# A change to a kernel

A Trainium2 kernel in raw Bass. Each change is traced through the code before it is run; then its result is given, and at the end why.

## The inputs

From the reference program:

~~~python
D_MODEL = 2048
BATCH = 1
SEQ = 512
DEPTH = 1
D_MIX = D_MODEL
WIDTH_A = D_MIX // 2
WIDTH_B = D_MIX - WIDTH_A
CHUNK = 128
HEADS_A = 8
DH_A = WIDTH_A // HEADS_A
HEADS_B = 16
DH_B = WIDTH_B // HEADS_B
Q_BLOCK = 128
EPS = 1e-6
SPLIT_SIZES = (WIDTH_A, WIDTH_A, WIDTH_A, WIDTH_B, WIDTH_B, WIDTH_B, WIDTH_B, HEADS_B)
D_IN = sum(SPLIT_SIZES)
DEPTH_2 = 2
GRID_W = 64
CTX_LEN = 256
GLA_HEADS = 4
GLA_DK = 256
GLA_DV = 256
GLA_KEY_W = GLA_HEADS * GLA_DK
GLA_VAL_W = GLA_HEADS * GLA_DV
GLA_GATE_RANK = 16
GLA_TAU = 16.0
GLA_CHUNK = 64
CONV_W = D_MODEL // 2
CONV_K = 3
POOL_W = D_MODEL
POOL_WINDOWS = (2, 4, 8, 16)
POOL_GROUP = POOL_W // len(POOL_WINDOWS)
E_SIZES = (GLA_KEY_W, GLA_VAL_W, GLA_GATE_RANK, GLA_GATE_RANK, GLA_KEY_W, GLA_VAL_W,
           CONV_W, CONV_W, CONV_W, CONV_W)
E_IN = sum(E_SIZES)
E_STATE_COLS = GLA_KEY_W + GLA_VAL_W + 2 * GLA_GATE_RANK
E_MIX = GLA_VAL_W + CONV_W
O_IN = 2 * POOL_W
LN_EPS = 1e-5
_drawn_inputs = setup_inputs
def setup_inputs(seed=0):
    out = dict(first_inputs(seed))
    for name, value in second_inputs(seed + 1).items():
        if name != "x":
            out[name + "_2"] = value
    return out
def setup_inputs(seed=0):
    import zlib
    import numpy as np
    out = dict(_drawn_inputs(seed))
    spreads = {}
    factors = {'b_ada': 4.917,
     'ln_v_b': 8.0,
     'ctx_2': 8.0,
     'c_ctx_2': 8.0,
     'b_ada_2': 6.424,
     'w_gate_f_2': 8.0,
     'b_gate_f_2': 8.0,
     'w_gate_b_2': 8.0,
     'b_gate_b_2': 8.0,
     'gla_norm_w_2': 47.913,
     'pool_scale_2': 46.305}
    for name, (base, spread) in spreads.items():
        noise = np.random.default_rng([zlib.crc32(name.encode()), seed]).standard_normal(out[name].shape)
        drawn = base * np.exp(spread * noise) if base else spread * noise
        out[name] = jnp.asarray(drawn.astype(out[name].dtype))
    for name, factor in factors.items():
        out[name] = (out[name] * factor).astype(out[name].dtype)
    return out
~~~

## The kernel

This version passes the check below. Parts that the changes do not touch are left out, as marked.

~~~python
import numpy as np
import concourse.bass as bass
from concourse import mybir
P = 128
D = 2048
S = 512
SC = 256
KT = D // P
GC = 512
NT = S // P
NTC = SC // P
EPS, LN_EPS = 1e-6, 1e-5
ALPHA = float(np.float32(4.0 ** 0.25))
TAU = 16.0
HEADS_A, HEADS_B, DH_B = 8, 16, 64
# ... lines 16 to 22 left out
def plan():
    g = []
    def add(name, w, col, n, mode, operand, kt=KT, tile0=0, tok=S, width=GC):
# ... lines 26 to 56 left out
    kc = 0
# ... lines 58 to 62 left out
    hosts = [("f", 0), ("q", 0), ("q", 1), ("k", 0), ("k", 1), ("v", 0), ("v", 1), ("gb", 0), ("gb", 1),
             ("wo1", 0), ("wo1", 1), ("wo1", 2), ("wo1", 3), ("ck", 1), ("cv", 0), ("ek", 1), ("eq", 0), ("eq", 1),
             ("ev", 0), ("ev", 1), ("egb", 1), ("wo2", 0), ("wo2", 1), ("wo2", 2), ("wo2", 3),
             ("xp", 1), ("xp", 2), ("xp", 3)]
    for x in g:
        if (x["name"], x["i"]) in hosts:
            x["part"] = 8 + hosts.index((x["name"], x["i"]))
    return g, first, total
GROUPS, FIRST, CHUNKS = plan()
DVE_EVAC = ("wo1", "wo2", "wo3", "xp", "pool")
N_START = 8
VEC = {}
# ... lines 75 to 82 left out
T_CROSS, T_TAKEN, T_OUT = 5, 1, 2
T_HEAD = T_ENTER + T_LOGIT + T_DIAGONAL
assert T_HEAD + sum(T_LEVEL) + T_CROSS + T_TAKEN + T_OUT == 2 * KT
assert KT in [T_HEAD + sum(T_LEVEL[:n + 1]) for n in range(len(LEVELS))]
# ... lines 87 to 92 stand in the diff
def k_tile(g, t):
    return WO2_TILES[t] if g["name"] == "wo2" else g["tile0"] + t
def split_behind(n, t):
    g = GROUPS[n]
# ... lines 97 to 109 left out
def early(n):
    if n and GROUPS[n - 1]["operand"] == GROUPS[n]["operand"] or GROUPS[n]["name"] in ("cr", "pool"):
# ... lines 112 to 120 left out
TMP = 0
AT_X_TOK, AT_START, AT_WS_RAW = 0, 8192, 16384
AT_RSTD_X, AT_PARK = 6144, 6656
START_RING, SLABS, SLAB = 6, 4, 4
# ... lines 125 to 129 left out
AT_CTOK, AT_KC, AT_VC, AT_RC, AT_WGC = 8704, 8704, 10752, 12800, 13056
# ... lines 131 to 138 left out
class Build:
    def __init__(self, nc, A, out):
# ... lines 141 to 144 left out
        self.op_hi = sb("op_hi", [P, KT, S], f32r)
        self.op_lo = sb("op_lo", [P, KT, S], f32r)
# ... lines 147 to 155 left out
        self.mod = sb("mod", [P, 144 + 32])
# ... lines 157 to 160 left out
        self.ps = nc.alloc_psum_tensor("ps", [P, 8, GC], f32)
# ... lines 162 to 170 left out
        self.c_sp = nc.dram_tensor("conv_spill", (P, 2 * GLA_HEADS, 4 * S), f32, kind="Internal").ap()
        self.sems = {}
        self.bank_free = [self.sem("even_banks_free"), self.sem("odd_banks_free")]
# ... lines 174 to 177 left out
    def at(self, word, *shape):
        n = 1
        for k in shape:
            n *= k
        assert word + n <= ARENA, (word, shape)
        v = self.arena[:, word:word + n]
        if len(shape) == 2:
            v = v.rearrange("p (a b) -> p a b", a=shape[0])
        if len(shape) == 3:
            v = v.rearrange("p (a b c) -> p a b c", a=shape[0], b=shape[1])
        return v
    def sem(self, name):
        if name not in self.sems:
            self.sems[name] = self.nc.alloc_semaphore(name)
        return self.sems[name]
    def weight(self, g):
        name, _, part = g["w"].partition(".")
# ... lines 195 to 204 left out
def ordinal(n):
    return sum(x["part"] is not None for x in GROUPS[:n])
# ... lines 207 to 211 left out
def sync_program(B, sp):
    A, sem, at = B.A, B.sem, B.at
# ... lines 214 to 234 left out
            sp.wait_ge(sem("part_tile"), 2 * (m - START_RING) + 2)
# ... lines 236 to 247 left out
        first = k_tile(g, 2 * m) - g["tile0"]
# ... lines 249 to 251 left out
    def modulation(n, m):
        part, o = GROUPS[n]["part"], ordinal(n)
# ... lines 254 to 261 left out
            sp.wait_ge(sem("part_tile"), KT * o + 2 * m - 2)
# ... lines 263 to 265 left out
        before = n and GROUPS[n - 1]["part"] is not None
# ... lines 267 to 321 left out
    def beside_store(k, i):
        sp.wait_ge(sem("beside_left"), i * 8 + (4 * k + 8))
        rows = B.c_sp[:, 2 * i + k, :] if isinstance(i, int) else \
            B.c_sp[:, bass.ds(i * 2 + k, 1), :].rearrange("p o w -> p (o w)")
        sp.dma_start(rows, B.a_raw[:, :, :, :].rearrange("p a b c -> p (a b c)")).then_inc(sem("beside_stored"), 16)
    def head_turn(i):
        g = GROUPS[FIRST["beside"]]
        for m in range(KT):
# ... lines 330 to 332 left out
            cols = slice(col, col + GC) if isinstance(i, int) else bass.ds(i * 2 * GC + col, GC)
# ... lines 334 to 367 left out
    for n, name in enumerate(names):
# ... lines 369 to 386 left out
        if name == "f":
            sp.wait_ge(sem("op_tile"), KT)
            sp.wait_ge(sem("va_used"), 4 * SLABS)
            for r, v in enumerate(("ln_v_g", "ln_v_b")):
                sp.dma_start(at(TMP, 2, 1024)[:, r, :], A[v].to_broadcast([P, 1024])).then_inc(sem("ln_rows_in"), 16)
        if name == "q" and g["i"] == 0:
            sp.wait_ge(sem("f_summed"), 1)
            sp.dma_start(B.f_sp, B.arena[96:112, AT_F:AT_F + S]).then_inc(sem("f_spilled"), 16)
            sp.wait_ge(sem("f_spilled"), 16)
            for b in range(NT):
                sp.dma_start(at(AT_FQ, NT, HEADS_B)[:, b, :],
# ... lines 398 to 404 stand in the diff
            gate_weights(B, sp, at(AT_WGC, 2, 1024), slice(0, 1024), sem("ctx_gates_in"))
    for j in range(4):
        sp.wait_ge(sem("out_rows"), j + 1)
        cols = slice(j * GC, (j + 1) * GC)
        sp.dma_start(B.out[0].rearrange("(t p) d -> p t d", p=P)[:, :, cols], at(AT_OUT, NT, D)[:, :, cols])\
            .then_inc(sem("out_done"), 16)
    sp.wait_ge(sem("out_done"), 64)
def gate_weights(B, sp, dst, cols, signal):
    for d, (w, b) in enumerate((("w_gate_f_2", "b_gate_f_2"), ("w_gate_b_2", "b_gate_b_2"))):
        sp.dma_start(dst[16 * d:16 * d + 16, d, :], B.A[w][0][:, cols]).then_inc(signal, 16)
        sp.dma_start(dst[32:33, d, :], B.A[b][0:1, cols]).then_inc(signal, 16)
N_ROW_LOADS = 12
LAG = 3
def pool_program(B, pool):
    nc, sem, at = B.nc, B.sem, B.at
# ... lines 420 to 427 left out
    n = FIRST["wo1"]
    pool.wait_ge(B.bank_free[n % 2], n // 2 + 1)
# ... lines 430 to 440 left out
def row_loads(B, act):
    A, sem = B.A, B.sem
    rows = B.Y[:, 15, :].rearrange("p (r c) -> p r c", c=P)
    loads = 0
    def vector(name, src):
        nonlocal loads
        k, n = VEC[name], src.shape[0]
        while n:
            r, q = divmod(k, P)
            m = min(n, P - q)
            act.dma_start(rows[q:q + m, r, :], src[0:m, :]).then_inc(sem("rows_in"), 16)
# ... lines 452 to 469 left out
def scalar_program(B, act):
    nc, sem, at, ps, Y = B.nc, B.sem, B.at, B.ps, B.Y
    ACT = mybir.ActivationFunctionType
    f32 = mybir.dt.float32
    Act = nc.scalar.activation
    def high_tile(c, width):
# ... lines 476 to 478 left out
        if c >= RING:
            act.wait_ge(sem("w_used"), c - RING + 1)
        Act(B.w_hi[:, c % RING, 0:width], B.w_raw[:, raw, c % 2, 0:width], ACT.Copy).then_inc(sem("hi_done"), 1)
    def step(n, t):
        c, k, width = GROUPS[n]["kc"], GROUPS[n]["kt"], GROUPS[n]["width"]
        after = GROUPS[n + 1]["width"] if n + 1 < len(GROUPS) else 0
# ... lines 485 to 488 left out
    def ahead(n):
        c, k, width = GROUPS[n]["kc"], GROUPS[n]["kt"], GROUPS[n]["width"]
        after = GROUPS[n + 1]["width"] if n + 1 < len(GROUPS) else 0
        if k == KT and after == width and not early(n) and not split_behind(n, 0) \
                and GROUPS[n]["name"] not in ("wo1", "ck", "cv", "wo2", "wo3"):
            with act.Fori(0, 2) as r:
                for t in range(c + 4, c + 12):
# ... lines 496 to 498 left out
                    act.wait_ge(sem("w_used"), r * 8 + (t - RING + 1))
                    Act(B.w_hi[:, t % RING, 0:width], B.w_raw[:, raw, t % 2, 0:width],
                        ACT.Copy).then_inc(sem("hi_done"), 1)
# ... lines 502 to 508 left out
    def split_beside(n, t):
        g = GROUPS[n]
        for operand, k in split_behind(n, t):
# ... lines 512 to 519 left out
            if g["name"] == "pool" and t == 0:
                act.wait_ge(B.bank_free[(n - 1) % 2], (n - 1) // 2 + 1)
            high_operand(k)
    def high_operand(k):
        Act(B.op_hi[:, k, :], Y[:, k, :], ACT.Copy).then_inc(sem("op_high"), 1)
# ... lines 525 to 532 left out
            high_tile(GROUPS[n]["kc"] + 4 + t, GC)
# ... lines 534 to 539 left out
    def split_hi(operand, src, tok=S, tiles=KT, ready=None):
        if operand:
            last = max(x["kc"] + x["kt"] for x in GROUPS if x["operand"] == operand - 1)
            act.wait_ge(sem("w_used"), last)
        for t in range(tiles):
# ... lines 545 to 550 stand in the diff
            return at(TMP, 4, S)[:, t % 4, 0:tok]
        split_hi(operand, src, tok)
    def norm():
        sqr = at(AT_SQ, 2, 2048)
        for j in range(4):
# ... lines 556 to 564 left out
        Act(r, r, ACT.Exp, scale=-0.5).then_inc(sem("deviation"), 1)
    def stream_squares(n, t):
        g = GROUPS[n]
        if not (g["name"] == "wo1" and g["i"] and t == 3 or g["name"] == "cr" and t == 0):
            return
        j = n - 1 - FIRST["wo1"]
        act.wait_ge(B.bank_free[(n - 1) % 2], (n - 1) // 2 + 1)
        if j:
            act.wait_ge(sem("stream_squares_added"), j)
        Act(at(AT_SQ, 2048), Y[:, 4 * j:4 * j + 4, :].rearrange("p a b -> p (a b)"),
            ACT.Square).then_inc(sem("stream_squared"), 1)
# ... lines 576 to 581 stand in the diff
            act.wait_ge(sem("variance"), 2)
            Act(at(AT_RSTD, S), at(AT_RSTD, S), ACT.Ln)
        if place == ("ck", 0, 3):
            nc.scalar.drain()
            Act(at(AT_RSTD, S), at(AT_RSTD, S), ACT.Exp, scale=-0.5).then_inc(sem("deviation"), 1)
        for d, at_tile in enumerate((5, 13)):
            if place == ("ck", 0, at_tile):
# ... lines 589 to 591 left out
            if place == ("ck", 0, at_tile + 1):
                nc.scalar.drain()
                Act(tc[:, d, :], tc[:, d, :], ACT.Exp, scale=-1.0)
            if place == ("ck", 0, at_tile + 2):
                nc.scalar.drain()
                Act(tc[:, d, :], tc[:, d, :], ACT.Ln, bias=1.0).then_inc(sem("ctx_log"), 1)
        for d, at_tile in enumerate((7, 11)):
            if place == ("ck", 1, at_tile):
                act.wait_ge(sem("ctx_sums"), d + 1)
                act.wait_ge(sem("ctx_gates"), d + 1)
                Act(pair(d, 0), context_banks(ps, 0), ACT.Exp, scale=1.0 / TAU)
                Act(pair(d, 1), context_banks(ps, 1), ACT.Exp, scale=1.0 / TAU).then_inc(sem("ctx_decays"), 1)
        if g["name"] == "cv" and not g["i"] and t in (1, 4, 7, 10):
            j = t // 3
            act.wait_ge(sem("normed"), j + 1)
            for k in range(4 * j, 4 * j + 4):
                scale = B.vec[:, VEC["final_g"] + k:VEC["final_g"] + k + 1]
# ... lines 609 to 611 left out
        if place == ("cv", 1, 9):
            act.wait_ge(sem("ctx_states"), 1)
            Act(states[:, 0:2, :], ps[:, 0:2, :], ACT.Copy)
            Act(states[:, 2:4, :], ps[:, 6:8, :], ACT.Copy).then_inc(sem("states_out"), 1)
        if place == ("ek", 0, 12):
            act.wait_ge(sem("ctx_states"), 2)
            Act(states[:, 4:8, :], ps[:, 4:8, :], ACT.Copy).then_inc(sem("states_out"), 1)
# ... lines 619 to 633 left out
    def deviation(k):
        act.wait_ge(sem("variance"), k + 3)
        r = at(AT_RSTD, S)
        Act(r, r, ACT.Ln, bias=B.eps[:, 0:1])
        nc.scalar.drain()
        Act(r, r, ACT.Exp, scale=-0.5).then_inc(sem("deviation"), 1)
# ... lines 640 to 642 left out
    def normed_operand():
        n = first_use(5)
        act.wait_ge(sem("w_used"), GROUPS[n]["kc"])
        for t in range(KT):
            act.wait_ge(sem("tile_normed"), t + 1)
            if t >= 4:
                act.wait_ge(sem("op_tile"), KT * 5 + t - 3)
# ... lines 650 to 652 left out
            Act(B.op_hi[:, t, :], x, ACT.Copy).then_inc(sem("op_high"), 1)
# ... lines 654 to 667 left out
    for t in range(KT):
        act.wait_ge(sem("turned"), t + 1)
        Act(Y[:, t, :], ps[:, 1 + t % 4, :], ACT.Copy).then_inc(sem("x_turned"), 1)
    norm()
    for slab in range(SLABS):
        for t in range(SLAB):
            k = SLAB * slab + t
            act.wait_ge(sem("modulated"), k + 1)
            Act(B.op_hi[:, k, :], slab_input(B, slab)[:, t, :], ACT.Copy).then_inc(sem("op_high"), 1)
    for c in range(4):
        high_tile(c, GROUPS[FIRST["f"]]["width"])
    for n, g in enumerate(GROUPS):
# ... lines 680 to 689 left out
        if name == "va":
            va = at(AT_VA, NT, 1024)[:, :, i * GC:(i + 1) * GC]
            if i == 0:
                act.wait_ge(sem("va_used"), 4 * (SLABS - 1) + 2)
                Act(va, ps[:, 0:4, :], ACT.Gelu).then_inc(B.bank_free[0], 1)
            else:
# ... lines 696 to 698 left out
                Act(va[:, 3, :], at(AT_PARK, S), ACT.Gelu).then_inc(B.bank_free[1], 1)
# ... lines 700 to 704 left out
        bank = 4 * (n % 2)
        free = B.bank_free[n % 2]
        if name not in DVE_EVAC:
            act.wait_ge(sem("w_used"), g["kc"] + g["kt"])
        banks = ps[:, bank:bank + 4, :]
        if name == "f":
# ... lines 711 to 713 left out
            Act(f, ps[96:112, bank, :], ACT.Identity, bias=B.bf[96:112, :]).then_inc(free, 1)
# ... lines 715 to 717 left out
            Act(f2, f2, ACT.Exp, scale=-1.0)
            nc.scalar.drain()
            Act(f2, f2, ACT.Ln, bias=1.0).then_inc(sem("f_log"), 1)
            act.wait_ge(sem("value_variance"), 1)
            Act(B.small[:, 0:4], B.small[:, 0:4], ACT.Sqrt).then_inc(sem("value_deviation"), 1)
        if name == "q":
            if i == 0:
                act.wait_ge(sem("spilled"), 16)
            Act(Y[:, 8 + 4 * i:12 + 4 * i, :], banks, ACT.Copy, scale=DH_B ** -0.5).then_inc(free, 1)
        if name == "k":
            Act(at(AT_K, 8, S)[:, 4 * i:4 * i + 4, :], banks, ACT.Copy).then_inc(free, 1)
        if name == "v":
            Act(at(AT_V, NT, 1024)[:, :, i * GC:(i + 1) * GC], banks, ACT.Copy).then_inc(free, 1)
# ... lines 731 to 734 left out
        if name in TMP_USERS:
            act.wait_ge(sem("tmp_free"), tmp_uses(n) + 1)
            Act(at(TMP, 4, S), banks, ACT.Silu).then_inc(sem("tmp_full"), 1)
            nc.scalar.drain().then_inc(free, 1)
        if name == "gb" and i == 1:
# ... lines 740 to 746 stand in the diff
            Act(at(AT_KC, NTC, 1024)[:, :, i * GC:(i + 1) * GC], ps[:, bank:bank + 2, :], ACT.Copy).then_inc(free, 1)
        if name == "cv":
            Act(at(AT_VC, NTC, 1024)[:, :, i * GC:(i + 1) * GC], ps[:, bank:bank + 2, :], ACT.Copy).then_inc(free, 1)
            if i == 1:
                from_mod(3)
        if name == "r":
            act.wait_ge(sem("gates_cleared"), 2)
            Act(B.arena[0:32, AT_RT:AT_RT + S], ps[0:32, bank, :], ACT.Copy).then_inc(free, 1)
        if name == "ek":
            act.wait_ge(sem("spilled"), 80)
            Act(Y[:, 4 * i:4 * i + 4, :], banks, ACT.Copy).then_inc(free, 1)
        if name == "eq":
            Act(Y[:, 8 + 4 * i:12 + 4 * i, :], banks, ACT.Copy, scale=DK ** -0.5).then_inc(free, 1)
        if name == "ev":
            Act(at(AT_VE, NT, 1024)[:, :, i * GC:(i + 1) * GC], banks, ACT.Copy).then_inc(free, 1)
# ... lines 762 to 792 left out
def modulated(operand):
    return MOD_OPERANDS[operand]
UNITS = NT * HEADS_B
def attention_scalar(B, act):
    nc, sem, at, ps, Y = B.nc, B.sem, B.at, B.ps, B.Y
    ACT = mybir.ActivationFunctionType
    Act = nc.scalar.activation
    logit, p_t = at(AT_LOGIT, 2, S), at(AT_PT, 2, S)
    kc = GROUPS[FIRST["ua"]]["kc"]
# ... lines 802 to 804 left out
    def high_to(tiles):
        nonlocal made
        while made < tiles:
# ... lines 808 to 810 left out
            act.wait_ge(sem("w_used"), c - RING + 1)
            Act(B.w_hi[:, c % RING, :], B.w_raw[:, c // 2 % RAW, c % 2, :], ACT.Copy).then_inc(sem("hi_done"), 1)
            made += 1
    def pair_out(q):
        act.wait_ge(sem("o_turned"), q + 3)
        Act(Y[:, 8 + q, :], ps[:, 6, :], ACT.Copy).then_inc(sem("o_taken"), 1)
    for u in range(UNITS + 1):
# ... lines 818 to 830 left out
        if u % 16 == 15:
            turn = u // 16
            act.wait_ge(sem("w_used"), kc + KT * (turn + 1))
# ... lines 834 to 844 left out
def gla_scalar(B, act):
    nc, sem, at, ps, Y = B.nc, B.sem, B.at, B.ps, B.Y
    ACT = mybir.ActivationFunctionType
    Act = nc.scalar.activation
# ... lines 849 to 852 left out
    kc = GROUPS[first]["kc"]
# ... lines 854 to 856 left out
    act.wait_ge(sem("part_tile"), KT * ordinal(first))
    with act.Fori(0, GLA_HEADS) as i:
        made = 4
        def high_to(tiles):
            nonlocal made
            while made < tiles:
# ... lines 863 to 865 left out
                act.wait_ge(sem("w_used"), i * 32 + (c - RING + 1))
                Act(B.w_hi[:, c % RING, :], B.w_raw[:, c // 2 % RAW, c % 2, :], ACT.Copy).then_inc(sem("hi_done"), 1)
                made += 1
        def leave(k):
            act.wait_ge(sem("w_used"), i * 32 + (kc + KT * (k + 1)))
            act.wait_ge(sem("beside_stored"), i * 32 + 16 * (k + 1))
            out = B.a_raw[:, :, :, :].rearrange("p a b c -> p (a b) c")
            for b in range(4):
                Act(out[:, b, :], ps[:, b, :], ACT.Copy).then_inc(sem("beside_left"), 1)
# ... lines 875 to 878 left out
        Act(M[:, 1, :, :], Y[:, bass.ds(i * 2 + 8, 2), :], ACT.Copy).then_inc(sem("head_staged"), 1)
# ... lines 880 to 883 left out
        Act(tmp, tmp, ACT.Exp, scale=-1.0)
        high_to(6)
        nc.scalar.drain()
        Act(tmp, tmp, ACT.Ln, bias=1.0).then_inc(sem("g_log"), 1)
        high_to(9)
        act.wait_ge(sem("totals"), i + 1)
        Act(B.small[:, 16:32], tot, ACT.Exp, scale=1.0 / TAU).then_inc(sem("block_decays"), 1)
        for n in range(len(LEVELS)):
            act.wait_ge(sem("distances"), i * len(LEVELS) + n + 1)
            x = level_buffer(B, n).rearrange("p w a s -> p (w a s)")
            Act(x, x, ACT.Exp, scale=1.0 / TAU).then_inc(sem("decays"), 1)
# ... lines 895 to 903 left out
        Act(tmp[:, 2:4, :], E, ACT.Exp, scale=1.0 / TAU).then_inc(sem("cross_decays"), 1)
        high_to(32)
        act.wait_ge(sem("cross_scores"), i + 1)
        for j in range(NT):
            if j:
                last = Act(am[:, j, 0:P * j], ps[:, 4 + j, 0:P * j], ACT.Copy)
            if j < NT - 1:
                last = Act(am[:, j, P * (j + 1):S], ps[:, 4 + j, P * (j + 1):S], ACT.Copy)
# ... lines 912 to 920 left out
        Act(at(AT_R, 1, S), at(AT_R, 1, S), ACT.Exp, scale=-0.5).then_inc(sem("o_deviation"), 1)
        high_to(36)
    nc.scalar.drain().then_inc(B.bank_free[(FIRST["egb"] - 1) % 2], GLA_HEADS)
    nc.scalar.drain().then_inc(B.bank_free[FIRST["egb"] % 2], GLA_HEADS)
def tensor_program(B, pe):
    nc, sem, at, ps, Y = B.nc, B.sem, B.at, B.ps, B.Y
    f32 = mybir.dt.float32
    mm = nc.tensor.matmul
    def turn(out, src, rows=P):
        return nc.tensor.transpose(out, src, B.ident[0:rows, 0:rows])
    def reduce_parts(parity, out, vectors=2):
        for v in range(vectors):
            for j in range(4):
                last = mm(out[:, 4 * v + j:4 * v + j + 1], B.acc[:, parity, v, j * P:(j + 1) * P], B.ones[:, 0:1],
# ... lines 935 to 940 stand in the diff
        hi, lo = B.w_hi[:, slot, :], B.w_lo[:, slot, :]
        if g["mode"] == "T":
            w, tok = g["width"], g["tok"]
            blocks = [(j, min(P, w - j * P)) for j in range((w + P - 1) // P)]
            for j, m in blocks:
                if left:
                    left(j)
                if j == 2 and t == 0 and g["name"] in ("wo2", "wo3") and g["i"] == 2:
                    pe.wait_ge(sem("shift_taken"), ("wo2", "wo3").index(g["name"]) + 1)
                if j == 3 and taken is not None:
# ... lines 951 to 957 stand in the diff
                          start=False, stop=last_t)
        else:
            for j in range(g["tok"] // P):
                if j == 3 and taken is not None:
# ... lines 962 to 968 stand in the diff
        return last
    def group(n, r=None):
        g = GROUPS[n]
        c = lambda v, per: v if r is None else r * per + v
        if n >= 2:
            pe.wait_ge(B.bank_free[n % 2], c(n // 2, 1))
        pending = n >= 2 and GROUPS[n - 2]["part"] is not None
        taken = c(ordinal(n - 1), 2) if pending else None
        hook = n >= 1 and GROUPS[n - 1]["part"] is not None
        if g["name"] in ("ek", "r") and n in (FIRST["ek"], FIRST["r"]):
# ... lines 979 to 985 stand in the diff
                pe.wait_ge(sem("shift_added"), ("wo2", "wo3").index(g["name"]) + 1)
                mm(ps[:, 4 * ((n + 1) % 2) + 2, :], B.ones, at(AT_SUM, S), start=True, stop=True)\
                    .then_inc(sem("shift_summed"), 1)
            context_beside(n, t)
            if hook and t == 5:
                o = ordinal(n)
                pe.wait_ge(sem("part_tile"), c(KT * o, 2 * KT))
                pe.wait_ge(B.bank_free[(n - 1) % 2], c((n - 1) // 2 + 1, 1))
                reduce_parts((o - 1) % 2, ps[:, 4 * ((n + 1) % 2) + 3, :],
                             2 if ctx_part(GROUPS[n - 1]["part"]) else 1).then_inc(sem("part_summed"), 1)
    def last_sums(k):
        n = FIRST[("wo2", "wo3")[k]] + 3
        bank = 4 * ((n + 1) % 2)
        pe.wait_ge(B.bank_free[(n - 1) % 2], (n - 1) // 2 + 1)
        pe.wait_ge(sem("squares_added"), 3 * k + 3)
        mm(ps[:, bank, :], B.ones, at(AT_SUM, S), start=True, stop=False)
        mm(ps[:, bank + 1, :], B.ones, at(AT_QSUM, S), start=True, stop=False)
        for t in range(4):
            pe.wait_ge(sem("centred"), 7 * k + 4 + t)
            last = mm(ps[:, bank, :], B.ones, Y[:, 12 + t, :], start=False, stop=t == 3)
# ... lines 1006 to 1017 left out
    def context_logits(d):
        if d == 0:
            pe.wait_ge(B.bank_free[FIRST["cr"] % 2], FIRST["cr"] // 2 + 1)
            pe.wait_ge(sem("part_taken"), ordinal(FIRST["cr"]))
# ... lines 1022 to 1031 left out
    def context_sums(d):
# ... lines 1033 to 1037 left out
        for t in range(NTC):
            for c in range(2):
                out = ps[:, CONTEXT_BANKS[2 * t + c], :]
                last = mm(out, tri, la[:, 2 * t + c, :], start=True, stop=t != d)
                if t == d:
                    last = mm(out, B.ones, la[:, 2 * (1 - t) + c, :], start=False, stop=True)
        last.then_inc(sem("ctx_sums"), 1)
    def context_states(half):
        cv = FIRST["cv"] + half
        pe.wait_ge(B.bank_free[cv % 2], cv // 2 + 1)
        if half:
            pe.wait_ge(sem("states_out"), 1)
        else:
            pe.wait_ge(sem("ctx_keys"), 2)
            pe.wait_ge(sem("ctx_decays"), 2)
            pe.wait_ge(sem("part_taken"), ordinal(FIRST["cv"]))
        keys, vc = at(AT_TC, 2, 2, 1024), at(AT_VC, NTC, 1024)
        banks = (4, 5, 6, 7) if half else (0, 1, 6, 7)
        for k in range(2):
            h = 2 * half + k
            for d in range(2):
                for a in range(2):
                    for t in range(NTC):
                        last = mm(ps[:, banks[2 * k + d], a * DK:(a + 1) * DK],
# ... lines 1062 to 1069 stand in the diff
        if place == ("ck", 0, 4):
            context_logits(0)
        if place == ("ck", 0, 12):
            context_logits(1)
        if place == ("ck", 1, 6):
            context_sums(0)
        if place == ("ck", 1, 10):
            context_sums(1)
        if place == ("cv", 1, 7):
            context_states(0)
        if place == ("ek", 0, 3):
            context_states(1)
    rows = Y[:, 15, :].rearrange("p (r c) -> p r c", c=P)
    pe.wait_ge(sem("rows_in"), 16 * N_ROW_LOADS)
    pe.wait_ge(sem("const_in"), 16)
    for r in range((NVEC + P - 1) // P):
        k = min(P, NVEC - r * P)
        last = turn(ps[:, 0, r * P:r * P + k], rows[0:k, r, :], k)
    last.then_inc(sem("columns"), 1)
    pe.wait_ge(sem("x_in"), 16)
    x_tok = at(AT_X_TOK, NT, D)
    for t in range(KT):
# ... lines 1092 to 1095 left out
        last.then_inc(sem("turned"), 1)
    pe.wait_ge(sem("ws_in"), 16)
    for h in range(HEADS_A):
        last = turn(ps[:, 5 + h // 4, h % 4 * P:(h % 4 + 1) * P], at(AT_WS_RAW, HEADS_A, P)[:, h, :])
# ... lines 1100 to 1118 left out
    for slab in range(SLABS):
        for m in value_order(slab):
# ... lines 1121 to 1126 left out
            for k in range(2):
                if slab < SLABS - 1 and b % 4 == 3 and k == 1:
                    reduce_slab(slab + 1)
                for j in range(3 if b % 2 else 4):
                    if b % 2 == 0 and j == 0:
                        pe.wait_ge(sem("modulated"), va_block(b)[1] + k + 1)
# ... lines 1133 to 1137 left out
    F = FIRST
    group(F["f"])
    run(F["q"], 1)
    run(F["k"], 1)
    run(F["v"], 1)
    mixer_tensor(B, pe, reduce_parts)
    attention_tensor(B, pe, tile_products)
# ... lines 1145 to 1161 stand in the diff
    group(F["ek"])
    group(F["r"])
    group(F["r"] + 1)
    run(F["eq"], 1)
    run(F["ev"], 1)
    o = ordinal(F["beside"])
    pe.wait_ge(sem("part_taken"), o - 1)
    pe.wait_ge(sem("part_tile"), KT * o)
    reduce_parts((o - 1) % 2, ps[:, 7, :], 1).then_inc(sem("part_summed"), 1)
    gla_tensor(B, pe, tile_products)
    run(F["egb"], 1)
    run(F["wo2"], 1)
    run(F["wo2"] + 2, 1)
    last_sums(0)
    run(F["xp"], 1)
    run(F["xp"] + 2, 1)
    run(F["gt"], 1)
    run(F["gt"] + 2, 1)
    for i in range(4):
        group(F["pool"] + i)
    run(F["wo3"], 2)
# ... lines 1183 to 1192 left out
def mixer_tensor(B, pe, reduce_parts):
    nc, sem, at, ps, Y = B.nc, B.sem, B.at, B.ps, B.Y
    mm = nc.tensor.matmul
    for n in (FIRST["v"], FIRST["v"] + 1):
        pe.wait_ge(B.bank_free[n % 2], n // 2 + 1)
    o = ordinal(FIRST["v"] + 2)
    pe.wait_ge(sem("part_taken"), o - 1)
    pe.wait_ge(sem("part_tile"), KT * o)
    reduce_parts((o - 1) % 2, ps[:, 7, :]).then_inc(sem("part_summed"), 1)
    pe.wait_ge(sem("value_normed"), 2)
    for h in range(HEADS_A):
        if h == HEADS_A - 1:
            pe.wait_ge(sem("part_taken"), o)
# ... lines 1206 to 1214 left out
def attention_tensor(B, pe, tile_products):
    nc, sem, at, ps, Y = B.nc, B.sem, B.at, B.ps, B.Y
    mm = nc.tensor.matmul
    keys, v = at(AT_K, 8, S), at(AT_V, NT, 1024)
    logit, p_t, o_tok = at(AT_LOGIT, 2, S), at(AT_PT, 2, S), at(AT_OTOK, 2, NT, P)
    kc = GROUPS[FIRST["ua"]]["kc"]
    def tile(s):
        turn, t = divmod(s, KT)
        pe.wait_ge(sem("hi_done"), kc + s + 1)
        def left(bank):
            pe.wait_ge(sem("gate_left"), 4 * turn + bank + 1)
        tile_products(GROUPS[FIRST["ua"] + turn], 0, (kc + s) % RING, t, kc + s + 1, left=left if t == 0 else None)\
            .then_inc(sem("w_used"), 1)
# ... lines 1228 to 1232 left out
    for s in range(UNITS + 2):
        outputs = (s - 11) // 8 if s >= 11 and s % 8 == 3 else None
        if s < UNITS:
            pair, half, b = s // 8, s // 4 % 2, s % 4
            rows = slice(DH_B * half, DH_B * (half + 1))
            pe.wait_ge(sem("score_slots"), s + 1)
            mm(ps[:, 4 + s % 2, 0:P * (b + 1)], Y[rows, 8 + pair, b * P:(b + 1) * P],
               keys[rows, pair, 0:P * (b + 1)], start=True, stop=True).then_inc(sem("scores"), 1)
# ... lines 1241 to 1266 left out
def gla_tensor(B, pe, tile_products):
    nc, sem, at, ps = B.nc, B.sem, B.at, B.ps
    mm = nc.tensor.matmul
# ... lines 1270 to 1275 left out
    kc = GROUPS[FIRST["beside"]]["kc"]
    with pe.Fori(0, GLA_HEADS) as i:
# ... lines 1278 to 1287 left out
                    .then_inc(sem("w_used"), 1)
# ... lines 1289 to 1292 left out
        pe.wait_ge(sem("part_taken"), ordinal(FIRST["beside"]))
# ... lines 1294 to 1340 left out
        for a in range(2):
            cols = slice(a * P, (a + 1) * P)
# ... lines 1343 to 1355 left out
def vector_program(B, dve):
    nc, sem, at, ps, Y = B.nc, B.sem, B.at, B.ps, B.Y
# ... lines 1358 to 1360 left out
    def low_tile(c, width):
        dve.wait_ge(sem("hi_done"), c + 1)
        if c >= RING:
            dve.wait_ge(sem("w_used"), c - RING + 1)
        V.tensor_tensor(B.w_lo[:, c % RING, 0:width], B.w_raw[:, c // 2 % RAW, c % 2, 0:width],
                        B.w_hi[:, c % RING, 0:width].bitcast(f32), ALU.subtract).then_inc(sem("lo_done"), 1)
    def part_tile(n, t):
        part, o = GROUPS[n]["part"], ordinal(n)
        vectors = [(VEC["c"] if part < 12 else VEC["c2"])] + ([VEC["cc"]] if ctx_part(part) else [])
        if o:
            dve.wait_ge(B.a_in[t // 2 % 2], 16 * (4 * (o - 1) + t // 4 + 1))
            x = B.a_raw[:, t // 2 % 2, t % 2, :]
        else:
            k = SLABS * KT + t // 2
            dve.wait_ge(B.start_in[k % START_RING], 16 * (k // START_RING + 1))
            x = at(AT_START, START_RING, 2, GC)[:, k % START_RING, t % 2, :]
        if o or t:
            dve.wait_ge(sem("part_tile"), KT * o + t)
        for v, first in enumerate(vectors):
            col = B.vec[:, first + t:first + t + 1]
            sums = B.acc[:, o % 2, v, :]
            if t == 0:
                last = V.tensor_scalar(sums, x, col, None, ALU.mult)
            else:
                last = V.scalar_tensor_tensor(out=sums, in0=x, scalar=col, in1=sums, op0=ALU.mult, op1=ALU.add)
        last.then_inc(sem("part_tile"), 1)
# ... lines 1387 to 1397 stand in the diff
                if CONV_AT[j] == (g["i"], t):
                    conv_tile(j)
    def begun(n):
        return POOL_STEPS if n and GROUPS[n - 1]["name"] == "xp" else early(n)
    def ahead(n):
        g = GROUPS[n]
        c, k, width, part = g["kc"], g["kt"], g["width"], g["part"]
        after = GROUPS[n + 1]["width"] if n + 1 < len(GROUPS) else 0
        before = GROUPS[n - 1]["part"] if n else None
        if k == KT and after == width and not begun(n) and part is None and before is None and g["name"] != "egb" \
                and not split_behind(n, 0) and g["name"] not in ("ck", "cv", "wo3"):
            with dve.Fori(0, 2) as r:
                for t in range(8):
                    x = c + 4 + t
                    dve.wait_ge(sem("hi_done"), r * 8 + (x + 1))
                    dve.wait_ge(sem("w_used"), r * 8 + (x - RING + 1))
# ... lines 1414 to 1442 left out
    def take_part(part, bank, count):
# ... lines 1444 to 1447 left out
        V.drain().then_inc(sem("part_taken"), 1)
    def put_part(part, sums, col):
        bias = B.vec[:, VEC["b_ada"] + 4 * part:VEC["b_ada"] + 4 * part + 4]
# ... lines 1451 to 1454 left out
    def split_lo(t, src, tok=S, signal=True):
        V.tensor_tensor(B.op_lo[:, t, 0:tok], src, B.op_hi[:, t, 0:tok].bitcast(f32), ALU.subtract)\
            .then_inc(sem("op_tile"), 1)
    def last_use(operand):
        return max(x["kc"] + x["kt"] for x in GROUPS if x["operand"] == operand)
    def modulate(operand, shift, scale, src, tok=S, ready=None):
        if operand:
            dve.wait_ge(sem("w_used"), last_use(operand - 1))
        buf = at(TMP, 4, S)
        base = modulated(operand)
        V.drain()
        n = first_use(operand)
        for t in range(KT + 2):
            if t < KT:
                if t >= 4:
                    dve.wait_ge(sem("op_tile"), KT * operand + t - 3)
                if ready:
                    ready(t)
                V.tensor_scalar(buf[:, t % 4, 0:tok], src(t), B.mod[:, scale + t:scale + t + 1],
                                B.mod[:, shift + t:shift + t + 1], ALU.mult, ALU.add).then_inc(sem("modulated"), 1)
            if t >= 2:
                u = t - 2
                dve.wait_ge(sem("op_high"), KT * operand + u + 1)
                dve.wait_ge(sem("modulated"), base + u + 1)
                split_lo(u, buf[:, u % 4, 0:tok], tok)
                if 4 <= u < 4 + early(n):
                    step(n, u - 4)
    def low_operand(operand, k):
        dve.wait_ge(sem("op_high"), split_count(operand, k))
        split_lo(k, Y[:, k, :])
    def split_beside(n, t):
        for operand, k in split_behind(n, t):
# ... lines 1487 to 1514 left out
    def statistics_beside(n, t):
# ... lines 1516 to 1527 left out
        if i and t == SQUARED_AT:
# ... lines 1529 to 1534 left out
            if i == 3 and not k:
                b, gain = (B.vec[:, VEC[v]:VEC[v] + 16] for v in ("ln_b", "ln_g"))
                shift, scale = B.mod[:, 96:112], B.mod[:, 112:128]
# ... lines 1538 to 1544 left out
    def statistics(k):
        n = FIRST[("wo2", "wo3")[k]] + 3
        bank = 4 * ((n + 1) % 2)
# ... lines 1548 to 1565 left out
    def normed_operand():
# ... lines 1567 to 1569 left out
        for p in range(KT // 2):
            for t in (2 * p, 2 * p + 1):
                dve.wait_ge(sem("op_high"), KT * 5 + t + 1)
                split_lo(t, at(TMP, 4, S)[:, t % 4, :])
# ... lines 1574 to 1578 left out
    def stream_statistics(n, t):
        g = GROUPS[n]
        if not (g["name"] == "wo1" and g["i"] and t == SQUARED_AT or g["name"] == "cr" and t == SQUARED_AT):
            return
        j = n - FIRST["wo1"]
        dve.wait_ge(sem("stream_squared"), j)
        add_tiles(AT_SQUARES, at(AT_SQ, 4, S), j == 1)
# ... lines 1586 to 1593 stand in the diff
            V.tensor_scalar(at(AT_RSTD, S), ps[:, 7, :], 1.0 / D, EPS, ALU.mult, ALU.add).then_inc(sem("variance"), 1)
        for j, chunk_at in enumerate(((0, 6), (0, 11), (1, 6), (1, 12))):
            if place == ("ck",) + chunk_at:
                dve.wait_ge(sem("deviation"), 2)
                norm_chunk(j)
        for d, gates_at in enumerate(((0, 8), (1, 2))):
            if place == ("ck",) + gates_at:
# ... lines 1601 to 1605 left out
        for d in range(2):
            if place == ("cv", 1, 1 + 2 * d):
                dve.wait_ge(sem("ctx_decays"), d + 1)
                for k in (FIRST["ck"], FIRST["ck"] + 1):
                    dve.wait_ge(B.bank_free[k % 2], k // 2 + 1)
# ... lines 1611 to 1630 left out
    def slab_columns(slab):
        dve.wait_ge(sem("start_summed"), slab + 1)
        k = SLAB * slab
        bias = B.vec[:, VEC["b_ada"]:VEC["b_ada"] + 32].rearrange("p (v c) -> p v c", v=2)[:, :, k:k + SLAB]
        mod = B.mod[:, 0:32].rearrange("p (v c) -> p v c", v=2)[:, :, k:k + SLAB]
# ... lines 1636 to 1640 left out
    def slab_normed(slab):
        if slab >= 2:
            dve.wait_ge(sem("va_used"), 4 * (slab - 1))
            dve.wait_ge(sem("op_high"), SLAB * (slab - 1))
# ... lines 1645 to 1647 left out
    def slab_modulated(slab):
        x = slab_input(B, slab)
        for t in range(SLAB):
            k = SLAB * slab + t
            V.tensor_scalar(x[:, t, :], x[:, t, :], B.mod[:, 16 + k:17 + k], B.mod[:, k:k + 1],
                            ALU.mult, ALU.add).then_inc(sem("modulated"), 1)
    def slab_low(slab, t):
        k = SLAB * slab + t
        dve.wait_ge(sem("op_high"), k + 1)
        dve.wait_ge(sem("modulated"), k + 1)
# ... lines 1658 to 1703 left out
    def scaled(m):
        def ready(t):
# ... lines 1706 to 1713 left out
    for n, g in enumerate(GROUPS):
# ... lines 1715 to 1728 left out
        bank = 4 * (n % 2)
# ... lines 1730 to 1732 left out
            dve.wait_ge(sem("w_used"), g["kc"] + g["kt"])
# ... lines 1734 to 1786 left out
        if name in TMP_USERS:
# ... lines 1788 to 1792 left out
            V.tensor_tensor(Y[:, t:t + 4, :], Y[:, t:t + 4, :], at(TMP, 4, S), ALU.mult).then_inc(sem("tmp_free"), 1)
            if name in ("gb", "egb") and i == 1:
                V.drain().then_inc(sem("mixer_out"), 1)
                last_tiles(GROUPS[n + 1]["operand"])
        if name in ("wo1", "wo2", "wo3"):
# ... lines 1798 to 1802 left out
            for t in range(4):
                f = 4 * i + t
                last = V.scalar_tensor_tensor(out=Y[:, f, :], in0=ps[:, bank + t, :],
                                              scalar=B.mod[:, gate + f:gate + f + 1], in1=x[:, t, :],
# ... lines 1807 to 1816 left out
                V.tensor_tensor(s, Y[:, 0:2, :], Y[:, 2:4, :], ALU.add)
                V.drain()
                add_pair(AT_SUM)
                V.drain().then_inc(sem("shift_added"), 1)
            if k and i in (1, 2):
# ... lines 1822 to 1830 stand in the diff
                normed_operand()
            if name == "wo3" and i == 3:
                norm_tiles(0, 1)
                norm_tiles(1, 1)
                for t in range(2, KT, 2):
                    norm_tiles(t, 2)
        if name == "cv" and i == 1:
            modulate(3, 48, 64, y_tile, ready=scaled(1))
# ... lines 1839 to 1842 left out
        if name == "pool":
            if i == 0:
                m = FIRST["gt"] + 3
                for k in (m - 1, m):
                    dve.wait_ge(B.bank_free[k % 2], k // 2 + 1)
            for t in range(4):
                f = 4 * i + t
                last = V.scalar_tensor_tensor(out=Y[:, f, :], in0=ps[:, bank + t, :],
# ... lines 1851 to 1855 left out
def attention_vector(B, dve):
    nc, sem, at, ps, Y = B.nc, B.sem, B.at, B.ps, B.Y
# ... lines 1858 to 1860 left out
    kc = GROUPS[FIRST["ua"]]["kc"]
# ... lines 1862 to 1865 left out
    def low_to(tiles):
        nonlocal made
        while made < tiles:
            c = kc + made
            dve.wait_ge(sem("hi_done"), c + 1)
            dve.wait_ge(sem("w_used"), c - RING + 1)
# ... lines 1872 to 1875 left out
    def gated(turn):
        i = turn % 2
        dve.wait_ge(sem("tmp_full"), turn + 1)
# ... lines 1879 to 1916 left out
    nc, sem, at, ps, Y = B.nc, B.sem, B.at, B.ps, B.Y
# ... lines 1918 to 1926 left out
    kc = GROUPS[FIRST["beside"]]["kc"]
# ... lines 1928 to 1935 left out
                dve.wait_ge(sem("w_used"), i * 32 + (c - RING + 1))
# ... lines 1937 to 1960 left out
        both = Y.rearrange("p (w t) s -> p w t s", w=2)[:, :, bass.ds(i * 2, 2), :]
# ... lines 1962 to 2039 left out
    nc, sem, at, Y = B.nc, B.sem, B.at, B.Y
# ... lines 2041 to 2065 left out
        last = V.scalar_tensor_tensor(out=out[:, :, r, :], in0=out[:, :, r, :], scalar=1.0 / (b - a),
                                      in1=g[:, :, r, :], op0=ALU.mult, op1=ALU.subtract)
# ... lines 2068 to 2071 left out
    B = Build(nc, A, out)
# ... lines 2073 to 2119 left out
~~~

## The check

Each version is built for the chip and then run in the instruction-level simulator with its race detector on. The run must end, and the outputs must be finite and agree with the reference within bounds. A version can fail by a data race, a semaphore race, a deadlock, NaN or inf, wrong values, a read of memory that it has not written, or a refusal by the build. The simulator fills memory that was never written with NaN and refuses most reads of bytes that still belong to an earlier tile.

## Change 1, to the kernel above

~~~diff
--- before.py
+++ after.py
@@ -87,6 +87,9 @@
 CONTEXT_BANKS = (2, 3, 6, 7)
 def context_banks(ps, half):
     return ps[:, CONTEXT_BANKS[2 * half]:CONTEXT_BANKS[2 * half] + 2, :]
+def context_slot(ps, k):
+    return ps[:, 4 + k // 2 % 3, SC * (k % 2):SC * (k % 2) + SC]
+CONTEXT_SLOTS = 6
 def first_use(operand):
     return next(n for n, x in enumerate(GROUPS) if x["operand"] == operand)
 WO2_TILES = (0, 1, 2, 3, 8, 9, 10, 11, 12, 13, 14, 15, 4, 5, 6, 7)
@@ -398,7 +401,7 @@
                              B.f_sp[:, b * P:(b + 1) * P].rearrange("h p -> p h")).then_inc(sem("f_cols_in"), 16)
         if name in ("wo1", "wo2", "wo3"):
             residual(n)
-        if name == "wo1" and g["i"] == 3:
+        if name == "wo1" and g["i"] == 2:
             sp.dma_start(at(AT_CTOK, NTC, D), A["ctx_2"][0].rearrange("(n p) d -> p n d", p=P)).then_inc(sem("ctx_in"), 16)
         if name == "cr":
             sp.wait_ge(sem("gates_cleared"), 1)
@@ -545,6 +548,18 @@
             Act(B.op_hi[:, t, 0:tok], src(t), ACT.Copy).then_inc(sem("op_high"), 1)
             if 4 <= t < 4 + early(first_use(operand)):
                 step(first_use(operand), t - 4)
+    def context_operand(k):
+        last_host = FIRST["wo1"] + (2 if k < 12 else 3)
+        act.wait_ge(sem("part_taken"), ordinal(last_host))
+        act.wait_ge(sem("ctx_turned"), k + 1)
+        if k >= 4:
+            act.wait_ge(sem("op_tile"), KT * 2 + k - 3)
+        act.wait_ge(sem("w_used"), GROUPS[FIRST["wo1"] + 3]["kc"] + k + 1)
+        x = at(TMP, 4, S)[:, k % 4, 0:SC]
+        Act(x, context_slot(ps, k), ACT.Identity, scale=B.mod[:, 160 + k:161 + k], bias=B.mod[:, 144 + k:145 + k])\
+            .then_inc(sem("modulated"), 1)
+        nc.scalar.drain()
+        Act(B.op_hi[:, k, 0:SC], x, ACT.Copy).then_inc(sem("op_high"), 1)
     def from_mod(operand, tok=S, m=None):
         def src(t):
             act.wait_ge(sem("modulated"), modulated(operand) + t + 1)
@@ -576,6 +591,8 @@
     def context_beside(n, t):
         g = GROUPS[n]
         place = (g["name"], g["i"], t)
+        if place[:2] == ("wo1", 3) and t:
+            context_operand(t - 1)
         tc = at(AT_TC, 2, 2048)
         pair = lambda d, half: at(AT_TC + 2048 * d + 1024 * half, 2, GC)
         if place == ("ck", 0, 2):
@@ -740,7 +757,7 @@
             act.wait_ge(sem("mixer_out"), 1)
             last_tiles(1)
         if name == "wo1" and i == 3:
-            from_mod(2, SC)
+            context_operand(KT - 1)
         if name == "cr":
             Act(B.arena[0:32, AT_RC:AT_RC + SC], ps[0:32, bank, 0:SC], ACT.Copy).then_inc(free, 1)
         if name == "ck":
@@ -935,6 +952,7 @@
                           start=True, stop=True)
         return last
     def tile_products(g, n, slot, t, low, taken=None, left=None):
+        operand_low = KT * g["operand"] + g["tile0"] + t + 1
         bank = 4 * (n % 2)
         k = k_tile(g, t)
         first, last_t = t == 0, t == g["kt"] - 1
@@ -951,7 +969,9 @@
                     pe.wait_ge(sem("part_taken"), taken)
                 cols = slice(j * P, j * P + m)
                 mm(ps[0:m, bank + j, 0:tok], hi[:, cols], B.op_hi[:, k, 0:tok], start=first, stop=False)
-                mm(ps[0:m, bank + j, 0:tok], hi[:, cols], B.op_lo[:, k, 0:tok], start=False, stop=False)
+            pe.wait_ge(sem("op_tile"), operand_low)
+            for j, m in blocks:
+                mm(ps[0:m, bank + j, 0:tok], hi[:, j * P:j * P + m], B.op_lo[:, k, 0:tok], start=False, stop=False)
             pe.wait_ge(sem("lo_done"), low)
             for j, m in blocks:
                 last = mm(ps[0:m, bank + j, 0:tok], lo[:, j * P:j * P + m], B.op_hi[:, k, 0:tok],
@@ -962,7 +982,9 @@
                     pe.wait_ge(sem("part_taken"), taken)
                 rows = slice(j * P, j * P + P)
                 mm(ps[:, bank + j, :], B.op_hi[:, k, rows], hi, start=first, stop=False)
-                mm(ps[:, bank + j, :], B.op_lo[:, k, rows], hi, start=False, stop=False)
+            pe.wait_ge(sem("op_tile"), operand_low)
+            for j in range(g["tok"] // P):
+                mm(ps[:, bank + j, :], B.op_lo[:, k, j * P:j * P + P], hi, start=False, stop=False)
             pe.wait_ge(sem("lo_done"), low)
             for j in range(g["tok"] // P):
                 last = mm(ps[:, bank + j, :], B.op_hi[:, k, j * P:j * P + P], lo, start=False, stop=last_t)
@@ -979,7 +1001,7 @@
             pe.wait_ge(sem("states_out"), 1 + (n == FIRST["r"]))
         for t in range(g["kt"]):
             pe.wait_ge(sem("hi_done"), c(g["kc"] + t + 1, 32))
-            pe.wait_ge(sem("op_tile"), KT * g["operand"] + g["tile0"] + t + 1)
+            pe.wait_ge(sem("op_high"), KT * g["operand"] + g["tile0"] + t + 1)
             tile_products(g, n, (g["kc"] + t) % RING, t, c(g["kc"] + t + 1, 32),
                           taken if t == 0 else None).then_inc(sem("w_used"), 1)
             if g["name"] in ("wo2", "wo3") and g["i"] == 1 and t == SHIFT_AT:
@@ -1062,8 +1084,21 @@
                                   keys[:, d, t, h * DK + a * P:h * DK + (a + 1) * P],
                                   vc[:, t, h * DK:(h + 1) * DK], start=t == 0, stop=t == 1)
         last.then_inc(sem("ctx_states"), 1)
+    def turn_context(t):
+        n = FIRST["cr"] - 2
+        pe.wait_ge(B.bank_free[n % 2], n // 2 + 1)
+        pe.wait_ge(sem("ctx_in"), 16)
+        if t >= CONTEXT_SLOTS:
+            pe.wait_ge(sem("modulated"), modulated(2) + t - CONTEXT_SLOTS + 1)
+        for j in range(NTC):
+            last = turn(context_slot(ps, t)[:, j * P:(j + 1) * P], at(AT_CTOK, NTC, D)[:, j, t * P:(t + 1) * P])
+        last.then_inc(sem("ctx_turned"), 1)
     def context_beside(n, t):
         place = (GROUPS[n]["name"], GROUPS[n]["i"], t)
+        if place[:2] == ("wo1", 3):
+            turn_context(t)
+            if t == KT - 1:
+                pe.wait_ge(sem("modulated"), modulated(2) + KT)
         if place == ("ck", 0, 1):
             pe.wait_ge(sem("stream_squares_added"), 4)
             mm(ps[:, 7, :], B.ones, at(AT_SQUARES, S), start=True, stop=True).then_inc(sem("squares_summed"), 4)
@@ -1145,17 +1180,6 @@
     run(F["gb"], 1)
     run(F["wo1"], 1)
     run(F["wo1"] + 2, 1)
-    pe.wait_ge(sem("ctx_in"), 16)
-    c_tok = at(AT_CTOK, NTC, D)
-    for n in range(F["cr"] - 2, F["cr"]):
-        pe.wait_ge(B.bank_free[n % 2], n // 2 + 1)
-    for t in range(KT):
-        if t >= 4:
-            pe.wait_ge(sem("modulated"), modulated(2) + t - 3)
-        for j in range(NTC):
-            last = turn(ps[:, t % 4, j * P:(j + 1) * P], c_tok[:, j, t * P:(t + 1) * P])
-        last.then_inc(sem("ctx_turned"), 1)
-    pe.wait_ge(sem("modulated"), modulated(2) + KT)
     group(F["cr"])
     run(F["ck"], 1)
     run(F["cv"], 1)
@@ -1387,11 +1411,14 @@
     def step(n, t):
         g = GROUPS[n]
         after = GROUPS[n + 1]["width"] if n + 1 < len(GROUPS) else 0
+        hosts = g["part"] is not None and g["name"] != "f"
+        if hosts and t == KT - 1:
+            part_tile(n, t)
         if t < g["kt"] - 4:
             low_tile(g["kc"] + 4 + t, g["width"])
         elif after:
             low_tile(g["kc"] + 4 + t, after)
-        if g["part"] is not None and g["name"] != "f":
+        if hosts and t < KT - 1:
             part_tile(n, t)
         if g["name"] == "egb":
             for j in range(8):
@@ -1586,8 +1613,13 @@
         if j == 4:
             add_pair(AT_SQUARES)
         V.drain().then_inc(sem("stream_squares_added"), 1)
+    def context_low(k):
+        dve.wait_ge(sem("op_high"), KT * 2 + k + 1)
+        split_lo(k, at(TMP, 4, S)[:, k % 4, 0:SC], SC)
     def context_beside(n, t):
         place = (GROUPS[n]["name"], GROUPS[n]["i"], t)
+        if place[:2] == ("wo1", 3) and t >= 2:
+            context_low(t - 2)
         pair = lambda base, d, half: at(base + 2048 * d + 1024 * half, 2, GC)
         if place == ("ck", 0, 2):
             dve.wait_ge(sem("squares_summed"), 8)
@@ -1822,9 +1854,8 @@
                 V.drain().then_inc(sem("centred"), 1)
                 add_tiles(AT_SUM, Y[:, 4 * i:4 * i + 4, :])
             if name == "wo1" and i == 3:
-                def turned(t):
-                    dve.wait_ge(sem("ctx_turned"), t + 1)
-                modulate(2, 144, 160, lambda t: ps[:, t % 4, 0:SC], SC, ready=turned)
+                context_low(KT - 2)
+                context_low(KT - 1)
             if k and i == 3:
                 statistics(k - 1)
             if name == "wo2" and i == 3:
~~~

### Trace

1. Hunks in order.
- `context_slot`, `CONTEXT_SLOTS = 6`: slot k is bank `4 + k//2 % 3`, columns `SC*(k%2)` onward, so two 256-column slots per bank in banks 4, 5, 6.
- sync: the `ctx_2` load into `AT_CTOK` moves from wo1 i=2's successor to wo1 i=2.
- scalar: new `context_operand(k)` reads a PSUM slot, writes TMP slot k%4 and `op_hi[k]`, increments `modulated` and `op_high`. It is called at t=1..15 of wo1 i=3 with t-1, and with 15 at the group's end in place of `from_mod(2, SC)`.
- tensor: `tile_products` waits `op_tile` before the `op_lo` products, and `group` waits `op_high`. `turn_context(t)` runs after each tile of wo1 i=3, replacing the old block.
- vector: the last `part_tile` goes before `low_tile`. `context_low` replaces `modulate(2, ...)`.

2. Which banks does wo1 i=3 own? va evacuates with `bank_free[0]`, then `bank_free[1]`, so va is groups 0, 1. Then f is 2, q 3-4, k 5-6, v 7-8, four attention turns 9-12, gb 13-14, wo1 15-18, cr 19, ck 20-21. Agreement: ck i=0 (even, banks 0-3) runs beside `mm(ps[:, 7, :]`. Some of the plan is left out, but the count fits. So wo1 i=3 is n=18, banks 0-3, and n=17 used banks 4-7. `turn_context` waits `bank_free[1] >= 17//2+1 = 9`, so the evacuation of group 17 is complete. The part sums at t=5 go to `4*((18+1)%2)+3 = 7`, outside banks 4-6. That closes.

3. Is an operand tile overwritten while wo1 still reads it? ACT waits `w_used >= kc + k + 1`, set by the last product of tile k. TensorE matmuls complete in program order, so `op_hi[k]` and `op_lo[k]` are no longer read. DVE writes `op_lo[k]` only after `op_high >= 32+k+1`. Closed.

4. Are the modulation columns ready? The hosts list gives gb1 part 16, wo1 0..2 parts 17, 18, 19. `modulate(3, 48, 64)` makes parts 12-19 the shift and scale, four columns each, so context scale for k<12 needs parts through 18, hosted by group 16. `ordinal(17)` counts exactly through group 16. For k>=12, `ordinal(18)` adds part 19. `V.drain().then_inc(sem("part_taken"), 1)` follows the writes. `ctx_part` is left out, but the counts agree.

5. TMP slots: for k=4 ACT waits `op_tile >= 33`, hence `context_low(0)` is done; for k=15, 44, hence `context_low(11)`. The result `x` reaches the second Act after `nc.scalar.drain()`, and DVE reads it behind `op_high`. The first four slots follow gb1, whose TMP reads precede the `mixer_out` that ACT waited for. Where `residual` puts its rows is left out.

6. Can it deadlock? First trips: PE tile 0, turn 0; ACT at t=1 does its weight step and then k=0; DVE at t=2 does low 0. Middle: turn 6 waits `modulated >= base+1`, which ACT gives at t=1. ACT k=12 at t=13 needs the part summed at PE t=5; DVE's take step is left out, but must precede its t=14. Last: turn 15 waits base+10, then PE waits base+16; ACT k=15 runs with `ctx_turned` 16 and `op_tile` 44, the latter from DVE at t=13. The wait of DVE's evacuation on PE is `w_used`, which precedes that wait. No cycle is printed.

7. Does `modulated` now have two writers that can mix? DVE's increments for earlier operands precede ACT's, because ACT waited for them on `modulated`; DVE's next, `modulate(3)`, waits `w_used` of operand 2's last use. The total stays 16. Closed.

8. Does waiting `op_high` rather than `op_tile` lose an order? The `op_lo` reads are covered by `operand_low`, and PE waits `hi_done` for weights. For xp, the sum banks read by DVE's statistics are protected because ACT's `normed_operand` waits `tile_normed`, which follows them. `start=first` stays on the first product of each bank. Closed. The reordered `part_tile` only moves within DVE's queue. The moved ctx load: the old load also ran while group 17's squares were pending; the residual waits are left out.

9. Is each PSUM bank held by one engine at a time? Slot 0 is bank 4, columns 0-255; slot 1 is bank 4, columns 256-511. PE writes slot 0 and raises `ctx_turned` to 1. ACT then runs `Act(x, context_slot(ps, k), ACT.Identity, ...)` on bank 4. PE goes on to tile 1 and `turn_context(1)`, which transposes into bank 4. The guard is `if t >= CONTEXT_SLOTS:`, so t=1 waits for nothing from ACT's read of slot 0. Tile 1's waits (`hi_done`, `lo_done`, `op_high` and `op_tile` of operand 1) do not cover it either: ACT's step runs four weight tiles ahead.

10. The same at the wrap: t=6 writes slot 0 of bank 4 after `modulated >= base+1`, so ACT's read of slot 0 is done, but its read of slot 1, also bank 4, signals only at base+2. t=8 against slot 3 in bank 5 repeats it. The bytes are disjoint, yet the Trainium skill's PSUM page states that a TensorE write and a ScalarE read in one bank and quadrant collide even at different addresses, with wrong data, and that the guard must be by bank. The twelve or so products of tile 1 usually separate the two in time, but that is timing, not a wait. The removed block used `ps[:, t % 4, ...]`, one slot per bank, with a wait at distance four, so it had no such sharing.

11. Final ACT/PE hand-over: `modulated(2) + KT` at t=15 protects cr's bank 4 (n=19). Values and shapes are otherwise those of the old path: `Identity` with scale and bias columns gives the same affine.

12. Weighing: operand, TMP, semaphore and deadlock questions close on printed lines, apart from the residual layout. The remaining fault is the two-slot bank: ACT's read and PE's transpose in banks 4-6 are unordered, first at t=1. The pages do not say how the detector judges disjoint bytes and the gap of a tile's products, which leaves a real chance that nothing is reported. The forecast is a PSUM bank conflict, reported as a data race.

Verdict before the run: it fails with a data race (chance of passing: 46 in 100).

### Result

The version failed with a data race.

~~~text
PsumBankConflict: PSUM bank conflict (core 0): Activation READ(ps) and the earlier PE WRITE(ps) both use PSUM bank 4, partitions 0-31, and nothing orders them: the earlier instruction is PE instruction #3727 and engine Activation is only synchronized with PE instructions through #3725.
Prior Instruction I-17247 :  PE Matmult out=[dt.float32@ps_set+2432:[[4096, 128], [1, 128]]] in=[dt.float32@const_set:[[1408, 128], [1, 128]], dt.float32@arena_set+10880:[[17408, 128], [1, 128]]] start_tensor_calc=True stop_tensor_calc=True is_transpose=True tile_size=(128, 128) tile_position=(0, 0)  update:S[ctx_turned]++1
Current Instruction I-3471 : ACT Activation wait:S[w_used]>=257 out=[dt.float32@arena_set:[[17408, 128], [1, 256]]] in=[dt.float32@ps_set+2048:[[4096, 128], [1, 256]], dt.float32@mod_set+144:[[176, 128], [1, 1]], dt.float32@mod_set+160:[[176, 128], [1, 1]], 0] func=ActivationFunctionType.Identity  update:S[modulated]++1
~~~

## Trying a fix

Step 9 found this fault. `ps_set+2432` is slot 1 of bank 4, written by the `turn_context(1)` transpose #3727; `ps_set+2048` is slot 0, read by Activation, synchronized only through #3725. Each live slot needs its own bank, and reuse must wait for that bank's read.

~~~diff
--- before.py
+++ after.py
@@ -89,6 +89,6 @@
     return ps[:, CONTEXT_BANKS[2 * half]:CONTEXT_BANKS[2 * half] + 2, :]
 def context_slot(ps, k):
-    return ps[:, 4 + k // 2 % 3, SC * (k % 2):SC * (k % 2) + SC]
-CONTEXT_SLOTS = 6
+    return ps[:, 4 + k % 3, 0:SC]
+CONTEXT_SLOTS = 3
 def first_use(operand):
     return next(n for n, x in enumerate(GROUPS) if x["operand"] == operand)
~~~

Banks 4, 5 and 6 now hold one slot each, and `turn_context(t)` waits for the ACT read of tile t-3, the bank's last user; bank 7 stays with the part sums. The tighter wait should not deadlock: that read needs only earlier turns, earlier products and the part columns. No space is added. The main risk is a second fault hidden so far, in the left-out residual or squares layout beside TMP and `AT_CTOK`. Chance of passing: 72 in 100.

The patched version passed the check.

The run confirms that one slot per bank with reuse at distance three passes the simulator's check; it was not run on a chip. The patch cures the fault. It gives up three of six slots, so less turning ahead. "Each live slot needs its own bank" is too strong: whole-bank waits would also do. "Needs only earlier turns" leaves out `op_tile`, awaited from k=4. The residual risk, a guess at left-out lines, did not show.

## Why change 1 failed

The deciding rule is on the Trainium skill's PSUM page: a TensorE write and a ScalarE read in one bank and quadrant raise `PSUM_COLLISION` on a chip when they overlap, and the read mostly returns wrong data, disjoint columns included. Before the change, one slot per bank with a wait at distance four kept each bank's write and read in order.

The trace in hindsight. The forecast was right, and step 9 decided it. It told the pair as read then write; the message met the write first, which the same missing order allows.

Step 10 is false in "usually separate the two in time": in the failing run ACT was synchronized through #3725, two before #3727 and likely tile 1's last product, so those twelve products likely had finished before ACT's read began. Step 12 repeats that gap.

Step 10's wrap hazard is real in the failing code: t=6 waits base+1, while slot 1's read gives base+2. No run reached it. In the patched version no two slots share a bank, and each reuse waits for that bank's last read.

Steps 2, 4, 5, 6 and 8 rested partly on left-out lines. The passing run raised no fault there in the simulator, and the message's `w_used` of 257 gives kc = 256 for wo1 i=3.

To carry over. When a change lets two engines use one PSUM bank in the same 32-partition quadrant, check that the waits in both directions cover every access to that bank and quadrant, not only those to the same slot.
